# A change to a kernel

A Trainium2 kernel in raw Bass. Each change is traced through the code before it is run; then its result is given, and at the end why.

## The inputs

From the reference program:

~~~python
D_MODEL = 1024
BATCH = 1
SEQ = 256
DEPTH = 2
N_MIXERS = 2
EPS = 1e-6
ML_H = 4
ML_DV = 2 * D_MODEL // ML_H
ML_DQK = ML_DV // 2
ML_QK = ML_H * ML_DQK
ML_V = ML_H * ML_DV
ML_PROJ = 2 * ML_QK + 2 * ML_V + 2 * ML_H
ML_CHUNK = 64
CONV_K = 4
DA_DH = 64
DA_DV = 2 * DA_DH
DA_H = D_MODEL // DA_DV
DA_QK = DA_H * 2 * DA_DH
DA_PROJ = 2 * DA_QK + DA_H * DA_DV
DA_EPS = 1e-5
Q_BLOCK = 128
N_GROUPS = 4
EXPERTS_PER_GROUP = 8
N_EXPERTS = N_GROUPS * EXPERTS_PER_GROUP
TOP_K_IN_GROUP = 2
D_EXPERT = D_MODEL // 4
TOK_BLOCK = 128
kernel_name = 'hybrid_mlstm_diffattn_hmoe'
_drawn_inputs = setup_inputs
def setup_inputs(seed: int = 0) -> dict:
    key = jax.random.key(seed)
    ks = jax.random.split(key, 32)
    n_a = (DEPTH + 1) // 2
    n_b = DEPTH // 2
    D = D_MODEL
    def nrm(k, shape, scale):
        return jax.random.normal(k, shape, jnp.float32) * scale
    return {
        'x': nrm(ks[0], (BATCH, SEQ, D), 1.0),
        'norm_mix': 1.0 + nrm(ks[1], (DEPTH, D), 0.01),
        'norm_ffn': 1.0 + nrm(ks[2], (DEPTH, D), 0.01),
        'ml_w_in': nrm(ks[3], (n_a, D, ML_PROJ), D ** -0.5),
        'ml_conv': nrm(ks[4], (n_a, CONV_K, 2 * ML_QK), 0.5),
        'ml_b_i': nrm(ks[5], (n_a, ML_H), 0.1),
        'ml_b_f': jnp.linspace(3.0, 6.0, ML_H)[None, :] + nrm(ks[6], (n_a, ML_H), 0.01),
        'ml_norm': 1.0 + nrm(ks[7], (n_a, ML_V), 0.01),
        'ml_w_out': nrm(ks[8], (n_a, ML_V, D), ML_V ** -0.5),
        'da_w_in': nrm(ks[9], (n_b, D, DA_PROJ), D ** -0.5),
        'da_lq1': nrm(ks[10], (n_b, DA_DH), 0.1),
        'da_lk1': nrm(ks[11], (n_b, DA_DH), 0.1),
        'da_lq2': nrm(ks[12], (n_b, DA_DH), 0.1),
        'da_lk2': nrm(ks[13], (n_b, DA_DH), 0.1),
        'da_norm': 1.0 + nrm(ks[14], (n_b, DA_DV), 0.01),
        'da_w_out': nrm(ks[15], (n_b, DA_H * DA_DV, D), (DA_H * DA_DV) ** -0.5),
        'moe_w_group': nrm(ks[16], (DEPTH, D, N_GROUPS), D ** -0.5),
        'moe_b_group': nrm(ks[17], (DEPTH, N_GROUPS), 0.01),
        'moe_w_expert': nrm(ks[18], (DEPTH, D, N_EXPERTS), D ** -0.5),
        'moe_b_expert': nrm(ks[19], (DEPTH, N_EXPERTS), 0.01),
        'moe_w_gu': nrm(ks[20], (DEPTH, N_EXPERTS, D, 2 * D_EXPERT), D ** -0.5),
        'moe_w_down': nrm(ks[21], (DEPTH, N_EXPERTS, D_EXPERT, D), D_EXPERT ** -0.5),
        'final_norm': 1.0 + nrm(ks[22], (D,), 0.01),
    }
def setup_inputs(seed=0):
    import zlib
    import numpy as np
    out = dict(_drawn_inputs(seed))
    spreads = {}
    factors = {'ml_b_i': 64.0,
     'ml_norm': 12.755,
     'da_lq1': 6.59,
     'da_norm': 31.059,
     'moe_b_group': 26.403,
     'moe_b_expert': 10.792,
     'final_norm': 30.831,
     'norm_ffn': 6.371}
    for name, (base, spread) in spreads.items():
        noise = np.random.default_rng([zlib.crc32(name.encode()), seed]).standard_normal(out[name].shape)
        drawn = base * np.exp(spread * noise) if base else spread * noise
        out[name] = __import__('jax').numpy.asarray(drawn.astype(out[name].dtype))
    for name, factor in factors.items():
        out[name] = (out[name] * factor).astype(out[name].dtype)
    return out
~~~

## The kernel

This version passes the check below. Parts that the changes do not touch are left out, as marked.

~~~python
import math
from collections import deque
from contextlib import ExitStack
import concourse.bass as bass
from concourse import mybir
F32 = mybir.dt.float32
F32R = mybir.dt.float32r
BF16 = mybir.dt.bfloat16
I32 = mybir.dt.int32
U32 = mybir.dt.uint32
ALU = mybir.AluOpType
ACT = mybir.ActivationFunctionType
AX_X = mybir.AxisListType.X
P = 128
D = 1024
T = 256
NT = T // P
DC = D // P
# ... lines 19 to 28 left out
DVA = 128
# ... lines 30 to 40 left out
RING = 14
# ... lines 42 to 46 left out
CH = 512
BUFS = 4
# ... lines 49 to 54 left out
VALUE_BANK = (7, 7, 2, 3, 4, 4, 5, 5)
VALUE_COL = (0, 0, 0, 0, 0, 256, 0, 256)
# ... lines 57 to 97 left out
        self.slot, self.col, self.first = slot, col, first
# ... lines 99 to 136 left out
    places, prior = [], []
# ... lines 138 to 157 left out
C_DAN = C_MLN + VC
N_COLS = C_DAN + 1
def program(nc, x, norm_mix, norm_ffn, ml_w_in, ml_conv, ml_b_i, ml_b_f, ml_norm, ml_w_out,
# ... lines 161 to 163 left out
    with ExitStack() as ctx:
        def sb(name, shape, dt=F32):
            return ctx.enter_context(nc.sbuf_tensor(name, shape, dt))
        def sem(name):
            return ctx.enter_context(nc.semaphore(name))
        ring = sb("ring", [P, RING, UNIT])
        xres = sb("xres", [P, NT, D])
        x_at = -(-nc.sbuf_base // 32) * 32
        xTh = sb("xTh", [P, DC, T], F32R)
        xTl = sb("xTl", [P, DC, T], F32R)
# ... lines 174 to 179 left out
        big = sb("big", [P, 12 * 1024])
# ... lines 181 to 188 left out
        xn = big[:, 6144:8192].rearrange("p (i d) -> p i d", i=NT)
        w_row = big[:, 11264:11264 + XS].rearrange("p (o s) -> p o s", o=1)
        wk = sb("wk", [P, 2304])
# ... lines 192 to 208 left out
        keys_t = wk[0:E, 1440:1472]
# ... lines 210 to 222 left out
        lam_in = wk[:, 0:4 * DH].rearrange("p (n k) -> p n k", n=4)
        lam_x = wk[:, 4 * DH:6 * DH].rearrange("p (n k) -> p n k", n=2)
        ident = sb("ident", [P, P])
# ... lines 226 to 236 left out
        par_rows = sb("par_rows", [N_COLS, P])
        par = sb("par", [P, N_COLS])
        g_mix = sb("g_mix", [P, 2, DC])
        g_ffn = sb("g_ffn", [P, 2, DC])
        w_gate = sb("w_gate", [P, DC, 2 * HM])
# ... lines 242 to 248 stand in the diff
        hit = wh[:, 0:2, :]
        hit_1 = wl[:, 2:4, :]
        yh = wh[:, 0, :]
        yl = wh[:, 1, :]
        gT = wk[0:2 * HM, 2048:2048 + T]
# ... lines 254 to 263 left out
        st = sb("st", [P, 64])
# ... lines 265 to 272 left out
        rt = wk[:, 1024:1024 + 6 * NT * E].rearrange("p (n i e) -> p n i e", n=6, i=NT)
        asg = wk[:, 1472:1472 + NT * E // 2].bitcast(BF16).rearrange("p (i e) -> p i e", i=NT)
        zeros = sb("zeros", [P, E])
        rank_w = sb("rank_w", [P, E])
        ps = ctx.enter_context(nc.psum_tensor("ps", [P, 8, 512], F32))
        unit_loaded = [sem(f"unit_loaded{i}") for i in range(RING + SPARE)]
        h_made = sem("h_made")
        l_made = sem("l_made")
        chunk_used = sem("chunk_used")
# ... lines 282 to 311 left out
        xh_ready = sem("xh_ready")
        xl_ready = sem("xl_ready")
# ... lines 314 to 323 left out
        xs_dve = sem("xs_dve")
        x_loaded = sem("x_loaded")
        rms_diag_made = sem("rms_diag_made")
# ... lines 327 to 333 stand in the diff
        act_warm = sem("act_warm")
        warm_ready = sem("warm_ready")
        out_made = sem("out_made")
# ... lines 337 to 342 left out
        par_loaded = sem("par_loaded")
        consts_loaded = sem("consts_loaded")
        tables_made = sem("tables_made")
        pool_step = sem("pool_step")
        par_T = sem("par_T")
        par_ready = sem("par_ready")
# ... lines 349 to 353 left out
        xn_T = sem("xn_T")
# ... lines 355 to 399 left out
        wm_in = ml_w_in[0].rearrange("(p c) n -> p c n", c=DC)
# ... lines 401 to 403 left out
        def unit(u):
            p = PLACE[u]
            if p < RING:
                return ring[:, p, :]
            if p - RING == CHUNKS:
                return w_unit[:, :]
            if p - RING >= ROUNDED:
                return x_units[:, p - RING - ROUNDED, :]
            return big[:, SPARE_COL[p - RING]:SPARE_COL[p - RING] + UNIT]
        def loaded(u):
# ... lines 414 to 419 stand in the diff
            if spare == ROUNDED:
                sp.wait_ge(xnl_ready, NT * (layer + 1))
                sp.wait_ge(rounded_used, layer + 1)
            elif spare == RESIDUAL:
                sp.wait_ge(gath_mm, DC * (layer + 1))
            elif spare == CHUNKS:
                sp.wait_ge(chunk_used, 4 * (SPLIT0["da_out"] + U_DA_OUT if layer else SPLIT0["da_in"]))
            elif spare:
                sp.wait_ge(y_T, VC // 2 + HA // 2 * layer)
            elif layer:
                sp.wait_ge(apv, HA)
            else:
                sp.wait_ge(pv_mm, HM)
        def slot_free(sp, u):
# ... lines 434 to 436 left out
            if n in SPARE_AT[layer]:
                spare_free(sp, layer, SPARE_AT[layer].index(n))
            if old is None:
                return
            for stage, u0, n in MIX:
                if u0 <= old < u0 + n:
                    sp.wait_ge(l_made, 4 * (SPLIT0[stage] + old - u0 + 1))
# ... lines 444 to 446 left out
            sp.wait_ge(gu_mm if k < 2 else y_mm, layer * N_PART + LAST_PART[slot] + 1)
        @block.sync
        def _(sp):
            def load(u, src, shape):
                slot_free(sp, u)
                dst = unit(u).rearrange("p (c n) -> p c n", c=shape)
                sp.dma_start(dst, src).then_inc(loaded(u), 16)
            def load_in(u0, w, blocks, u_block=0):
                for n, nb in enumerate(blocks):
                    for k in range(2):
                        load(u0 + 2 * (u_block + n) + k, w[:, 4 * k:4 * k + 4, nb * CH:(nb + 1) * CH], 4)
            def load_out(u0, w, units):
                for k in range(units):
                    load(u0 + k, w[:, 2 * k:2 * k + 2, :], 2)
            def moe(layer):
# ... lines 462 to 465 left out
                def choose(slot):
                    kind = SLOTS[slot][0]
                    sp.wait_ge(experts_known if kind == "rank" else over_known, layer + 1)
                    at = SLOT_COL[slot]
                    chosen[slot] = (sp.value_load(expert_of[0:1, at:at + 1], min_val=0, max_val=E - 1),
                                    sp.value_load(used[0:1, at:at + 1], min_val=0, max_val=1))
                for n, (slot, j) in enumerate(UNITS_IN_ORDER):
# ... lines 473 to 476 left out
                    if kind == "kept":
                        src = gu[k, :, 4 * j:4 * j + 4, :] if j < 2 else dn[k, :, :, :]
                        load(u, src, src.shape[1])
# ... lines 480 to 483 left out
                    slot_free(sp, u)
                    src = gu[bass.ds(e, 1), :, 4 * j:4 * j + 4, :] if j < 2 else dn[bass.ds(e, 1), :, :, :]
                    sp.dma_start(unit(u).rearrange("p (c n) -> p c n", c=src.shape[2]),
                                 src.rearrange("e p c f -> p (e c) f"), cond=any_left).then_inc(loaded(u), 16)
            for i in range(NT):
# ... lines 489 to 495 stand in the diff
            for layer in range(2):
                sp.dma_start(w_rout[:, layer, :, E:], moe_w_group[layer].rearrange("(p c) g -> p c g", c=DC)).then_inc(consts_loaded, 16)
                sp.dma_start(w_rout[:, layer, :, 0:E], moe_w_expert[layer].rearrange("(p c) g -> p c g", c=DC)).then_inc(consts_loaded, 16)
                for i in range(NT):
                    sp.dma_start(b_rout[:, layer, i, E:], moe_b_group[layer:layer + 1, :].to_broadcast([P, G])).then_inc(consts_loaded, 16)
                    sp.dma_start(b_rout[:, layer, i, 0:E], moe_b_expert[layer:layer + 1, :].to_broadcast([P, E])).then_inc(consts_loaded, 16)
            for n, src in enumerate((da_lq1, da_lk1, da_lq2, da_lk2)):
                sp.dma_start(lam_in[:, n, :], src.to_broadcast([P, DH])).then_inc(consts_loaded, 16)
            load_in(0, wm_in, range(RING // 2, U_ML_IN // 2), RING // 2)
            load_out(U0_ML_OUT, wm_out, U_ML_OUT)
            moe(0)
            load_in(U0_DA_IN, wd_in, DA_BLOCKS)
            load_out(U0_DA_OUT, wd_out, U_DA_OUT)
            moe(1)
            last = max(u for u in range(U_ALL) if PLACE[u] == RING)
            slot, k = UNITS_IN_ORDER[last - U0_MOE1]
            sp.wait_ge(gu_mm if k < 2 else y_mm, N_PART + LAST_PART[slot] + 1)
            sp.dma_start(g_fin, final_norm.rearrange("(o d) -> o d", o=1).to_broadcast([P, D])).then_inc(g_fin_loaded, 16)
            for i in range(NT):
                for half in range(2):
                    sp.wait_ge(out_ready, 2 * i + half + 1)
                    cols = slice(half * 512, (half + 1) * 512)
                    sp.dma_start(out[0, i * P:(i + 1) * P, cols], xn[:, i, cols]).then_inc(out_stored, 16)
            sp.wait_ge(out_stored, 16 * 2 * NT)
        @block.gpsimd
        def _(pool):
            pool.dma_start(par_rows[C_CONV:C_MLN, :], ml_conv[0].rearrange("j (c p) -> (j c) p", p=P)).then_inc(par_loaded, 16)
            pool.dma_start(par_rows[C_MLN:C_DAN, :], ml_norm[0].rearrange("(c p) -> c p", p=P)).then_inc(par_loaded, 16)
            pool.dma_start(par_rows[C_DAN:N_COLS, :], da_norm).then_inc(par_loaded, 16)
            nc.gpsimd.memset(warm_in[:], 1.0).then_inc(warm_ready, 1)
            steps = [0]
            def done(ins):
                steps[0] += 1
                ins.then_inc(pool_step, 1)
                pool.wait_ge(pool_step, steps[0])
# ... lines 531 to 591 left out
        def _(act):
# ... lines 593 to 595 left out
                    act.wait_ge(act_warm, warmed[0])
                nc.scalar.activation(warm_out[:], warm_in[:], func).then_inc(act_warm, 1)
                warmed[0] += 1
# ... lines 599 to 605 stand in the diff
                nc.scalar.activation(st[:, 4:6], st[:, 2:4], ACT.Sqrt).then_inc(root_ready, NT)
            def last_norm():
                warm(ACT.Sqrt)
                for i in range(NT):
# ... lines 610 to 620 stand in the diff
                    act.wait_ge(chunk_used, ch - (BUFS - 1))
                nc.scalar.copy(wh[:, c % BUFS, :], src).then_inc(h_made, 1)
            def first_h(u0, ch0, n=BUFS):
                unit_is_there(act, u0)
                for c in range(n):
                    make_h(ch0 + c, c, unit(u0)[:, c * CH:(c + 1) * CH])
            def output(u0, ch0, chunks, T0, n, g_cols, ahead, between):
                def pair(b):
                    act.wait_ge(y_T, T0 // 2 + b + 1)
                    for c in (2 * b, 2 * b + 1):
                        nc.scalar.mul(xTh[:, c % DC, :], ps[:, 4 + b % 4, c % 2 * T:(c % 2 + 1) * T], g_cols(c)).then_inc(yh_ready, 1)
# ... lines 632 to 635 left out
                for c in range(BUFS, 2 * chunks):
                    if c % 4 == 0:
                        unit_is_there(act, u0 + c // 4)
                    make_h(ch0 + c, c, unit(u0 + c // 4)[:, c % 4 * CH:(c % 4 + 1) * CH])
                    if c % 2 and ahead <= (c - 1) // 2 < 4:
                        pair((c - 1) // 2)
# ... lines 642 to 648 stand in the diff
                    make_h(ch0 + 8 * nb + c, c, unit(u)[:, c % 4 * CH:(c % 4 + 1) * CH])
                    if nb and c in AFTER:
                        after(nb - 1, AFTER.index(c))
            act.wait_ge(warm_ready, 1)
            warm(ACT.Sqrt)
# ... lines 654 to 665 stand in the diff
                    act.wait_ge(chunk_used, 8 * (nb + 1))
                    if c >= 2:
                        act.wait_ge(qk_ready, c - 1)
                    w = par[:, C_CONV + (TAPS - 1) * QC + c:C_CONV + (TAPS - 1) * QC + c + 1]
                    nc.scalar.mul(conv_u[:, c % 2, :], ps[:, c % 8, 0:T], w).then_inc(conv_tap, 1)
# ... lines 671 to 673 left out
                if nb >= 4 and k % 2 == 0:
                    b, i = (nb - 4) % 4, k // 2
                    act.wait_ge(chunk_used, 8 * (nb + 1))
                    src = ps[:, (2 * b + i) % 8, :]
                    if nb < 8:
                        nc.scalar.copy(v_sb[:, i, b * DV:(b + 1) * DV], src).then_inc(vo_read, 1)
# ... lines 680 to 686 stand in the diff
                if nb == 6:
                    act.wait_ge(gate_pre, 1)
                    nc.scalar.activation(gr[:, 2, :], gr[:, 1, :], ACT.Exp, scale=-1.0).then_inc(act_step, 1)
                    act.wait_ge(act_step, 1)
                    nc.scalar.activation(gr[:, 3, :], gr[:, 2, :], ACT.Ln, bias=1.0).then_inc(gate_exp, 1)
                if nb == 8:
                    act.wait_ge(gate_rows, 1)
                    nc.scalar.activation(gr[:, 7, :], gr[:, 6, :], ACT.Exp, scale=-1.0).then_inc(gate_emt, 1)
# ... lines 695 to 700 left out
            for k in range(4):
                ml_after(11, k)
            first_h(U0_ML_OUT, 4 * SPLIT0["ml_out"])
            warm(ACT.Sqrt)
            def head_squares_ml(h):
                for k in range(2 * h, 2 * h + 2):
# ... lines 707 to 709 left out
                    nc.scalar.activation(iota, ps[:, 4 + k % 4, :], ACT.Square, scale=st[:, 48 + k:49 + k],
# ... lines 711 to 722 left out
            def experts(layer, first_two):
                n0 = layer * N_PART
                def window(n, at=None):
# ... lines 726 to 734 left out
                    nc.scalar.copy(xw[:, n % 2, :, :], Xs[:, :, bass.ds(at, PART_W)]).then_inc(xw_ready, 1)
                def y_high(n):
                    act.wait_ge(y_mm, n0 + n + 1)
                    nc.scalar.copy(y_rows(yh, n), y_sum(n)).then_inc(yh_made, 1)
# ... lines 739 to 743 left out
                for n in range(N_PART):
# ... lines 745 to 747 left out
                    nc.scalar.copy(upper, ps[64:128, 4 + n % 2, 0:256]).then_inc(upper_copied, 1)
# ... lines 749 to 757 left out
            def moe(layer):
                n = 2 * layer + 1
                warm(ACT.Sqrt)
                for i in range(NT):
                    act.wait_ge(res_done, 4 * (n - 1) + 2 * (i + 1))
                    nc.scalar.activation(sq_out, xres[:, i, :], ACT.Square, accum_out=st[:, i:i + 1]).then_inc(squares, 1)
                    act.wait_ge(res_T, 4 * layer + 2 * i + 2)
                    nc.scalar.copy(xrT[:, 4:8, i * P:(i + 1) * P], ps[:, 5 + 2 * i, :].rearrange("p (c t) -> p c t", c=4)).then_inc(xrT_act, 1)
# ... lines 766 to 768 left out
                    nc.scalar.mul(xnh[:, i, :], xres[:, i, :], st[:, 6 + i:7 + i]).then_inc(xnh_ready, 1)
# ... lines 770 to 779 left out
                for c in range(0, DC, 2):
                    act.wait_ge(gath_mm, DC * layer + c + 1)
                    nc.scalar.mul(Xs[:, c, 0:NPOS], ps[:, c, :], g_ffn[:, layer, c:c + 1]).then_inc(xs_act, 1)
# ... lines 783 to 804 left out
            def keep_turned(h):
                act.wait_ge(aw_T, h + 1)
                nc.scalar.copy(awT[h], ps[:, 6, 0:384]).then_inc(awT_ready, 1)
# ... lines 808 to 815 left out
            def values_kept(b, i):
                act.wait_ge(chunk_used, 4 * SPLIT0["da_in"] + 8 * (b + 5))
                act.wait_ge(rms_mix, NT)
                nc.scalar.mul(vA[:, i, b * 512:(b + 1) * 512], ps[:, 4 + i, :], st[:, 6 + i:7 + i]).then_inc(vo_read, 1)
# ... lines 820 to 851 left out
            def pair_h(b):
                act.wait_ge(y_T, VC // 2 + b + 1)
                for c in (2 * b, 2 * b + 1):
                    nc.scalar.mul(xTh[:, c, :], ps[:, PAIR_BANK[b], c % 2 * T:(c % 2 + 1) * T], lam_s[:, 6:7]).then_inc(yh_ready, 1)
# ... lines 856 to 878 left out
        def _(dve):
# ... lines 880 to 884 left out
            def both_squares(n):
                dve.wait_ge(squares, NT * (n + 1))
                nc.vector.tensor_scalar(st[:, 2:4], st[:, 0:2], 1.0 / D, EPS, ALU.mult, ALU.add).then_inc(ms_ready, NT)
            def both_rms(n):
# ... lines 889 to 900 stand in the diff
                    nc.vector.tensor_scalar(st[:, 2 + i:3 + i], st[:, i:i + 1], 1.0 / D, EPS, ALU.mult, ALU.add).then_inc(ms_ready, 1)
                    dve.wait_ge(root_ready, NT * 4 + i + 1)
                    done(nc.vector.reciprocal(st[:, 6 + i:7 + i], st[:, 4 + i:5 + i]))
                    dve.wait_ge(g_fin_loaded, 16)
                    for half in range(2):
# ... lines 906 to 919 stand in the diff
                                               scalar=g_mix[:, 1, c:c + 1], in1=xTh[:, c, :].bitcast(F32),
                                               op0=ALU.mult, op1=ALU.subtract).then_inc(xl_ready, 1)
            def make_l(ch, c, src):
                dve.wait_ge(h_made, ch + 1)
                b = c % BUFS
                nc.vector.tensor_tensor(wl[:, b, :], src, wh[:, b, :].bitcast(F32), ALU.subtract).then_inc(l_made, 1)
            def first_l(u0, ch0, n=BUFS):
                for c in range(n):
                    make_l(ch0 + c, c, unit(u0)[:, c * CH:(c + 1) * CH])
            def output(u0, ch0, chunks, T0, n, g_cols, ahead, between):
                def pair(b):
                    dve.wait_ge(yh_ready, T0 + 2 * b + 2)
                    for c in (2 * b, 2 * b + 1):
                        nc.vector.scalar_tensor_tensor(out=xTl[:, c % DC, :], in0=ps[:, 4 + b % 4, c % 2 * T:(c % 2 + 1) * T],
                                                       scalar=g_cols(c), in1=xTh[:, c % DC, :].bitcast(F32),
                                                       op0=ALU.mult, op1=ALU.subtract).then_inc(yl_ready, 1)
# ... lines 936 to 939 left out
                for c in range(BUFS, 2 * chunks):
                    make_l(ch0 + c, c, unit(u0 + c // 4)[:, c % 4 * CH:(c % 4 + 1) * CH])
                    if c % 2 and ahead <= (c - 1) // 2 < 4:
                        pair((c - 1) // 2)
                    if c % 4 == 3 and c // 4 + 3 < chunks // 2:
# ... lines 945 to 951 stand in the diff
            def split_small(h, l, w):
                done(nc.vector.tensor_copy(h, w))
                nc.vector.tensor_tensor(l, w, h.bitcast(F32), ALU.subtract).then_inc(small_split, 1)
            def add_out(i, half):
                sl = xres[:, i, half * 512:(half + 1) * 512]
                nc.vector.tensor_tensor(sl, sl, ps[:, 2 * i + half, :], ALU.add).then_inc(res_done, 1)
            def low_rows(layer, i):
                dve.wait_ge(xnh_ready, NT * layer + i + 1)
                nc.vector.scalar_tensor_tensor(out=xnl[:, i, :], in0=xres[:, i, :], scalar=st[:, 6 + i:7 + i], in1=xnh[:, i, :].bitcast(F32),
                                               op0=ALU.mult, op1=ALU.subtract).then_inc(xnl_ready, 1)
            def router_input(layer, chunks_done):
# ... lines 963 to 966 left out
                def mean_square(i):
                    dve.wait_ge(squares, NT * n + i + 1)
                    nc.vector.tensor_scalar(st[:, 2 + i:3 + i], st[:, i:i + 1], 1.0 / D, EPS, ALU.mult, ALU.add).then_inc(ms_ready, 1)
# ... lines 970 to 986 left out
            def residual(n, signal, count):
                for i in range(NT):
                    for half in range(2):
                        dve.wait_ge(signal, count)
                        sl = xres[:, i, half * 512:(half + 1) * 512]
                        sl = sl.rearrange("p (q d) -> p q d", q=2)
# ... lines 993 to 1017 stand in the diff
                c = 4 * nb + k
                u = conv_u[:, c % 2, :]
                src = ps[:, c % 8, 0:T]
                dve.wait_ge(conv_tap, c + 1)
                for tap in range(TAPS - 2, -1, -1):
                    lag = TAPS - 1 - tap
                    w = par[:, C_CONV + tap * QC + c:C_CONV + tap * QC + c + 1]
# ... lines 1025 to 1028 left out
                    else:
                        ins.then_inc(conv_done, 1)
                if c == 0:
# ... lines 1032 to 1038 stand in the diff
                        scaled = nc.vector.tensor_tensor(w_rout[:, layer, :, :], w_rout[:, layer, :, :],
                                                         g_ffn[:, layer, :].rearrange("p (c o) -> p c o", o=1).to_broadcast([P, DC, LOGITS]), ALU.mult)
                    scaled.then_inc(small_split, 1)
                    for n in range(2):
                        nc.vector.tensor_tensor_reduce(out=lam_x[:, n, :], in0=lam_in[:, 2 * n, :], in1=lam_in[:, 2 * n + 1, :],
                                                       scale=1.0, scalar=0.0, op0=ALU.mult, op1=ALU.add,
                                                       accum_out=lam_s[:, n:n + 1]).then_inc(lam_p, 1)
                if nb == 5:
                    dve.wait_ge(lam_e, 1)
                    done(nc.vector.tensor_tensor(lam_s[:, 4:5], lam_s[:, 3:4], lam_s[:, 2:3], ALU.subtract))
                    done(nc.vector.tensor_scalar(lam_s[:, 5:6], lam_s[:, 4:5], -LAMBDA_INIT, None, ALU.add))
                    done(nc.vector.tensor_scalar(lam_s[:, 6:7], par[:, C_DAN:C_DAN + 1], 1.0 - LAMBDA_INIT, None, ALU.mult))
# ... lines 1051 to 1057 left out
                if nb == 7:
                    dve.wait_ge(gate_exp, 1)
                    done(nc.vector.scalar_tensor_tensor(out=gr[:, 4, :], in0=gr[:, 4, :], scalar=0.0, in1=gr[:, 3, :],
                                                        op0=ALU.min, op1=ALU.subtract))
                    done(nc.vector.memset(gr[:, 3, :], 0.0))
                    done(nc.vector.tensor_tensor_scan(gr[:, 2, :], gr[:, 4, :], gr[:, 3, :], 0.0, ALU.add, ALU.add))
                    done(nc.vector.tensor_tensor(gr[:, 5, :], gr[:, 0, :], gr[:, 2, :], ALU.subtract))
# ... lines 1065 to 1118 left out
            def columns(bank, layer, lo, hi, made, known):
# ... lines 1120 to 1125 left out
                first = nc.vector.tensor_scalar(first_at[:, own], col_pos[0:1, own], -1.0, None, ALU.add)
                if known is experts_known:
                    first.then_inc(firsts_known, 1)
# ... lines 1129 to 1144 left out
            def experts(layer):
# ... lines 1146 to 1176 left out
                def y_low(n):
                    dve.wait_ge(yh_made, n0 + n + 1)
                    nc.vector.tensor_tensor(y_rows(yl, n), y_sum(n), y_rows(yh, n).bitcast(F32),
                                            ALU.subtract).then_inc(yl_made, 1)
# ... lines 1181 to 1199 left out
            def moe(layer):
# ... lines 1201 to 1232 left out
                nc.vector.tensor_tensor(st[:, 26:28], top[:, 1, :, 1], top[:, 1, :, 0], ALU.subtract).then_inc(ediff, 1)
# ... lines 1234 to 1272 left out
                done(nc.vector.tensor_tensor(per(FROM), per(CNT), per(LEFT), ALU.subtract))
# ... lines 1274 to 1284 left out
                done(nc.vector.tensor_tensor(st[:, 24:26], st[:, 16:18], st[:, 26:28], ALU.subtract))
                done(nc.vector.tensor_copy(gate_h[:], st[:, 24:28]))
                nc.vector.tensor_tensor(gate_l[:], st[:, 24:28], gate_h[:].bitcast(F32), ALU.subtract).then_inc(gates_known, 1)
# ... lines 1288 to 1292 left out
                done(nc.vector.tensor_scalar(per(OVER), per(LEFT), per(CAP), 0.0, ALU.subtract, ALU.max))
# ... lines 1294 to 1300 left out
            for b in range(DC // 2):
                if b < 2:
                    for c in (2 * b, 2 * b + 1):
                        make_l(4 * SPLIT0["da_in"] + c, c, unit(U0_DA_IN)[:, c * CH:(c + 1) * CH])
                raw_l(2 * b)
# ... lines 1306 to 1311 stand in the diff
                                        rms_row, ALU.mult).then_inc(qk_ready, 1)
            def maxima(h):
                k = 4 * (h % 2)
# ... lines 1315 to 1319 left out
            def combine(h):
# ... lines 1321 to 1325 left out
                for i in range(NT):
                    seg = slice(i * P, (2 * i + 1) * P)
# ... lines 1328 to 1330 left out
            def head_out_att(h):
                dve.wait_ge(apv, h + 1 if h < 4 else h // 2 * 2 + 2)
                for i in range(NT):
                    mul = nc.vector.tensor_scalar(og[:, i, h * DVA:(h + 1) * DVA], ps[:, VALUE_BANK[h], VALUE_COL[h] + i * P:VALUE_COL[h] + (i + 1) * P],
                                                  att_r[:, h, 2 * i:2 * i + 1], None, ALU.mult)
                mul.then_inc(apv_read, 1)
# ... lines 1337 to 1340 left out
            def half_out(half):
# ... lines 1342 to 1344 left out
                for i in range(NT):
                    o = og[:, i, half * HA // 2 * DVA:(half + 1) * HA // 2 * DVA].rearrange("p (h v) -> p h v", h=HA // 2)
                    r = st[:, 40 + HA * i + half * HA // 2:40 + HA * i + (half + 1) * HA // 2].rearrange("p (h o) -> p h o", o=1)
# ... lines 1348 to 1354 stand in the diff
                at = g - AHEAD
                if at == 28:
                    for h in VALUES_AT[at]:
                        head_out_att(h)
                make_l(4 * SPLIT0["da_in"] + 8 * nb + c, c, unit(U0_DA_IN + 2 * nb + c // 4)[:, c % 4 * CH:(c % 4 + 1) * CH])
# ... lines 1360 to 1372 left out
            def out_l(c):
                make_l(ch0 + c, c, unit(U0_DA_OUT + c // 4)[:, c % 4 * CH:(c % 4 + 1) * CH])
            def pair_l(b):
                dve.wait_ge(yh_ready, VC + 2 * b + 2)
                for c in (2 * b, 2 * b + 1):
                    nc.vector.scalar_tensor_tensor(out=xTl[:, c, :], in0=ps[:, PAIR_BANK[b], c % 2 * T:(c % 2 + 1) * T],
                                                   scalar=lam_s[:, 6:7], in1=xTh[:, c, :].bitcast(F32),
                                                   op0=ALU.mult, op1=ALU.subtract).then_inc(yl_ready, 1)
# ... lines 1381 to 1404 left out
        def _(pe):
            def split_mm(dst, lhs, rhs, start, stop):
# ... lines 1407 to 1420 stand in the diff
                return xTh[:, c, i * P:(i + 1) * P], xTl[:, c, i * P:(i + 1) * P]
            def w_chunk(ch, cols=slice(0, CH)):
                return wh[:, ch % BUFS, cols], wl[:, ch % BUFS, cols]
# ... lines 1424 to 1430 stand in the diff
                    for cc in range(4):
                        mm = split_mm(ps[:, (nb % 2) * 4 + cc, 0:T], w_chunk(ch, slice(cc * P, (cc + 1) * P)), x_c, c == 0, c == DC - 1)
                        if nb == 0 and cc == 0:
                            pe.matmul(ps[:, 0, T:2 * T], wg_h[:, c, :], x_c[0], start=False, stop=False, skip_group_check=True)
# ... lines 1435 to 1440 stand in the diff
                for c in range(DC):
                    ch = ch0 + 8 * nb + c
                    pe.wait_ge(l_made, ch + 1)
                    for i in range(NT):
                        mm = split_mm(ps[:, bank + i, :], x_tile(c, i), w_chunk(ch), c == 0, c == DC - 1)
# ... lines 1446 to 1482 left out
            def turn_residual(layer, i):
                pe.wait_ge(res_done, 8 * layer + 2 * (i + 1))
                for c in range(DC):
                    mm = pe.transpose(ps[:, 4 + 2 * i + c // 4, c % 4 * P:(c % 4 + 1) * P], xres[:, i, c:D:DC], ident[:])
# ... lines 1487 to 1501 stand in the diff
                pe.wait_ge(vo_read, 12)
                pe.wait_ge(gate_rows, 1)
                pe.wait_ge(gate_emt, 1)
                for i in range(NT):
                    for k, row in enumerate((5, 7)):
                        mm = pe.transpose(ps[:, 3, (2 * i + k) * HM:(2 * i + k + 1) * HM], gr[:, row, i * P:(i + 1) * P], ident[0:HM, 0:HM])
                mm.then_inc(gate_cols_mm, 1)
                for h in range(HM):
                    mm = pe.matmul(ps[:, h // 2, (h % 2) * T:(h % 2 + 1) * T], ident[0:HM, h:h + 1].to_broadcast([HM, P]), gr[:, 1, :], start=True, stop=True)
# ... lines 1511 to 1574 left out
            def experts(layer):
                n0, u0 = layer * N_PART, (U0_MOE0, U0_MOE1)[layer]
                opened = set()
                def gate_up(n):
# ... lines 1579 to 1582 left out
                    for c in range(DC):
# ... lines 1584 to 1586 left out
                        cols = unit(u)[:, c % 4 * CH:(c % 4 + 1) * CH].rearrange("p (g h f) -> p h g f", g=2, h=2)
# ... lines 1588 to 1592 left out
                def turn_a(n):
# ... lines 1594 to 1596 left out
                    pe.transpose(ps[:, 6, 0:2 * PART_W], a_sb[:, n % 2, :], ident[0:64, 0:64]).then_inc(a_T, 1)
# ... lines 1598 to 1639 left out
                def position_row():
                    pe.wait_ge(pos_known, layer + 1)
                    for k in range(2):
                        for i in range(NT):
                            mm = pe.matmul(ps[:, 2, k * T + i * P:k * T + (i + 1) * P], st[:, 56 + 2 * k + i:57 + 2 * k + i].to_broadcast([P, P]), ident[:],
                                           start=True, stop=True)
                    mm.then_inc(pos_mm, 1)
                for n in range(N_PART + 2):
# ... lines 1648 to 1658 left out
                    if n == N_PART:
                        down(n - 1)
                    if n >= 2:
# ... lines 1662 to 1670 stand in the diff
                        if c == 0:
                            pe.wait_ge(xrT_dve, NT * layer + i + 1)
                        if c == 4:
# ... lines 1674 to 1682 left out
                idle_products(10)
# ... lines 1684 to 1688 left out
                idle_products(8)
                for i in range(NT):
                    pe.wait_ge(hit_ready, 2 * layer + i + 1)
                    pe.wait_ge(xnh_ready, NT * layer + i + 1)
                    for c in range(DC):
                        mm = pe.matmul(ps[:, c, :], xnh[:, i, c:D:DC], hit[:, i, :], start=(i == 0), stop=False)
                mm.then_inc(rounded_used, 1)
                pe.wait_ge(xnl_ready, NT * (layer + 1))
                for c in range(DC):
                    for i in range(NT):
                        mm = pe.matmul(ps[:, c, :], xnl[:, i, c:D:DC], hit[:, i, :], start=False, stop=(i == NT - 1))
# ... lines 1700 to 1713 left out
            def a_scores(h):
# ... lines 1715 to 1717 left out
                for i in range(NT):
                    for c in range(2):
                        bank = ps[:, 2 - 2 * (h % 2) + c, :]
# ... lines 1721 to 1724 left out
                        mm = pe.matmul(bank[:, hi - P:hi], ident_b[:], neg_qk[:], start=False, stop=True, skip_group_check=True)
                mm.then_inc(asc_mm, 1)
            def turn_probs(h):
# ... lines 1728 to 1730 left out
                for n in range(3):
                    mm = pe.transpose(ps[:, 6, n * P:(n + 1) * P], ew[:, h % 2, 0, n * P:(n + 1) * P], ident[:])
# ... lines 1733 to 1744 left out
            def project_half_banks(nb, c):
                ch = 4 * SPLIT0["da_in"] + 8 * nb + c
                if nb == 0:
                    pe.wait_ge(xl_ready, DC + c + 1)
                pe.wait_ge(l_made, ch + 1)
                for cc in range(4):
                    dst = ps[:, QK_BANK[nb] + cc // 2, cc % 2 * T:(cc % 2 + 1) * T]
                    lhs = w_chunk(ch, slice(cc * P, (cc + 1) * P))
                    pe.matmul(dst, lhs[0], xTh[:, c, :], start=(c == 0 and cc % 2 == 0), stop=False, skip_group_check=True)
                    pe.matmul(dst, lhs[1], xTh[:, c, :], start=False, stop=False, skip_group_check=True)
                    mm = pe.matmul(dst, lhs[0], xTl[:, c, :], start=False, stop=(c == DC - 1), skip_group_check=True)
# ... lines 1756 to 1762 stand in the diff
                nb, c = 2 + g // 8, g % 8
                ch = 4 * SPLIT0["da_in"] + 8 * nb + c
                if g in SCORES_AT:
# ... lines 1766 to 1790 left out
            output(1, 4 * SPLIT0["da_out"], HA, VC, lambda dst, c, i: pe.transpose(dst, og[:, i, c * P:(c + 1) * P], ident[:]), da_before,
# ... lines 1792 to 1811 left out
~~~

## The check

Each version is built for the chip and then run in the instruction-level simulator with its race detector on. The run must end, and the outputs must be finite and agree with the reference within bounds. A version can fail by a data race, a semaphore race, a deadlock, NaN or inf, wrong values, a read of memory that it has not written, or a refusal by the build. The simulator fills memory that was never written with NaN and refuses most reads of bytes that still belong to an earlier tile.

## Change 1, to the kernel above

~~~diff
--- before.py
+++ after.py
@@ -242,7 +242,7 @@
         wg_h, wg_l = wg[:, 0, :, :], wg[:, 1, :, :]
         rms_diag = wk[:, 1536:1792].rearrange("p (i t) -> p i t", i=NT)
         rms_row = wk[:, 1792:2048]
-        x_fit = wk[:, 512:1536].rearrange("p (b t) -> p b t", b=4)
+        sq_first = big[:, 10240:12288].rearrange("p (i d) -> p i d", i=NT)
         xnh = xTh[:, :, :].rearrange("p c t -> p (c t)").rearrange("p (i d) -> p i d", i=NT)
         xnl = xTl[:, :, :].rearrange("p c t -> p (c t)").rearrange("p (i d) -> p i d", i=NT)
         g_fin = big[:, SPARE_COL[0]:SPARE_COL[0] + D]
@@ -327,7 +327,10 @@
         rms_row_mm = sem("rms_row_mm")
         rms_row_made = sem("rms_row_made")
         rms_mix = sem("rms_mix")
-        x_scaled = sem("x_scaled")
+        x_scaled_act = sem("x_scaled_act")
+        x_scaled_dve = sem("x_scaled_dve")
+        x_T = sem("x_T")
+        first_half_loaded = sem("first_half_loaded")
         g_mix_loaded = sem("g_mix_loaded")
         w_gate_loaded = sem("w_gate_loaded")
         conv_tap = sem("conv_tap")
@@ -414,6 +417,10 @@
             return unit_loaded[PLACE[u]]
         def unit_is_there(eng, u):
             eng.wait_ge(loaded(u), 16 * NTH[u])
+        def x_pair(t, i, b):
+            return t[:, i, :].rearrange("p (q c) -> p q c", c=DC)[:, :, 2 * b:2 * b + 2]
+        def x_turned(c, cols=slice(0, T)):
+            return ps[:, 4 + c % 4, c // 4 * T + cols.start:c // 4 * T + cols.stop]
         block = ctx.enter_context(nc.Block())
         MIX = [("ml_in", 0, U_ML_IN), ("ml_out", U0_ML_OUT, U_ML_OUT), ("da_in", U0_DA_IN, U_DA_IN), ("da_out", U0_DA_OUT, U_DA_OUT)]
         def spare_free(sp, layer, spare):
@@ -489,7 +496,11 @@
                 sp.dma_start(xres[:, i, :], x[0, i * P:(i + 1) * P, :]).then_inc(x_loaded, 16)
             sp.dma_start(g_mix[:], norm_mix.rearrange("l (p c) -> p l c", c=DC)).then_inc(g_mix_loaded, 16)
             sp.dma_start(w_gate[:], wm_in[:, :, U_ML_IN // 2 * 512:]).then_inc(w_gate_loaded, 16)
-            load_in(0, wm_in, range(RING // 2))
+            first = unit(0).rearrange("p (c n) -> p c n", c=4)
+            sp.dma_start(first[:, 0:2, :], wm_in[:, 0:2, 0:CH]).then_inc(first_half_loaded, 16)
+            sp.dma_start(first[:, 2:4, :], wm_in[:, 2:4, 0:CH]).then_inc(loaded(0), 16)
+            load(1, wm_in[:, 4:8, 0:CH], 4)
+            load_in(2, wm_in, range(1, RING // 2))
             sp.dma_start(b_i[:], ml_b_i.rearrange("o h -> h o")).then_inc(consts_loaded, 16)
             sp.dma_start(b_f[:], ml_b_f.rearrange("o h -> h o")).then_inc(consts_loaded, 16)
             sp.dma_start(g_ffn[:], norm_ffn.rearrange("l (p c) -> p l c", c=DC)).then_inc(consts_loaded, 16)
@@ -599,7 +610,7 @@
             def square(n, i):
                 if n:
                     act.wait_ge(res_done, 4 * (n - 1) + 2 * (i + 1))
-                nc.scalar.activation(xn[:, i, :], xres[:, i, :], ACT.Square,
+                nc.scalar.activation(xn[:, i, :] if n else sq_first[:, i, :], xres[:, i, :], ACT.Square,
                                      accum_out=st[:, i:i + 1]).then_inc(squares, 1)
             def both_roots(n):
                 act.wait_ge(ms_ready, NT * (n + 1))
@@ -610,11 +621,13 @@
                     square(4, i)
                     act.wait_ge(ms_ready, NT * 4 + i + 1)
                     nc.scalar.activation(st[:, 4 + i:5 + i], st[:, 2 + i:3 + i], ACT.Sqrt).then_inc(root_ready, 1)
+            def scaled(b):
+                nc.scalar.mul(x_pair(xn, 0, b), x_pair(xres, 0, b), st[:, 6:7]).then_inc(x_scaled_act, 1)
             def scaled_h(c):
-                act.wait_ge(x_scaled, c + 1)
-                nc.scalar.copy(xTh[:, c, :], x_fit[:, c % 4, :]).then_inc(xh_ready, 1)
+                act.wait_ge(x_T, c + 1)
+                nc.scalar.mul(xTh[:, c, :], x_turned(c), g_mix[:, 0, c:c + 1]).then_inc(xh_ready, 1)
             def raw_h(c):
-                act.wait_ge(xn_T, DC // 2 + c // 2 + 1)
+                act.wait_ge(xn_T, c // 2 + 1)
                 nc.scalar.mul(xTh[:, c, :], ps[:, 4 + c // 2, c % 2 * T:(c % 2 + 1) * T], g_mix[:, 1, c:c + 1]).then_inc(xh_ready, 1)
             def make_h(ch, c, src):
                 if ch >= BUFS:
@@ -642,7 +655,7 @@
                     if c % 4 == 3 and c // 4 + 3 < chunks // 2:
                         pair(c // 4 + 3)
             def split_block(u0, ch0, nb, after):
-                for c in range(BUFS if nb == 0 else 0, DC):
+                for c in range(DC):
                     u = u0 + 2 * nb + c // 4
                     if c % 4 == 0:
                         unit_is_there(act, u)
@@ -654,12 +667,26 @@
             act.wait_ge(x_loaded, 16 * NT)
             square(0, 0)
             both_roots(0)
+            act.wait_ge(first_half_loaded, 16)
+            make_h(0, 0, unit(0)[:, 0:CH])
+            act.wait_ge(rms_mix, 1)
+            scaled(0)
+            scaled(1)
+            act.wait_ge(g_mix_loaded, 16)
+            scaled_h(0)
+            scaled_h(1)
+            make_h(1, 1, unit(0)[:, CH:2 * CH])
+            scaled(2)
+            scaled_h(2)
             unit_is_there(act, 0)
-            make_h(0, 0, unit(0)[:, 0:CH])
-            for c in range(DC):
+            make_h(2, 2, unit(0)[:, 2 * CH:3 * CH])
+            scaled(3)
+            scaled_h(3)
+            make_h(3, 3, unit(0)[:, 3 * CH:4 * CH])
+            unit_is_there(act, 1)
+            for c in range(4, DC):
                 scaled_h(c)
-                if c + 1 < BUFS:
-                    make_h(c + 1, c + 1, unit(0)[:, (c + 1) * CH:(c + 2) * CH])
+                make_h(c, c, unit(1)[:, c % 4 * CH:(c % 4 + 1) * CH])
             def ml_after(nb, k):
                 c = 4 * nb + k
                 if nb < 4:
@@ -680,7 +707,8 @@
                     else:
                         nc.scalar.activation(og[:, i, b * DV:(b + 1) * DV], src, ACT.Sigmoid).then_inc(vo_read, 1)
             for nb in range(12):
-                split_block(0, 0, nb, ml_after)
+                if nb:
+                    split_block(0, 0, nb, ml_after)
                 if nb == 4:
                     act.wait_ge(lam_p, 2)
                     nc.scalar.activation(lam_s[:, 2:4], lam_s[:, 0:2], ACT.Exp).then_inc(lam_e, 1)
@@ -889,12 +917,13 @@
                 dve.wait_ge(root_ready, NT * (n + 1))
                 nc.vector.reciprocal(st[:, 6:8], st[:, 4:6]).then_inc(rms_mix, 1)
                 dve.wait_ge(rms_mix, n // 2 + 1)
+            def make_rms_diag():
                 for i in range(NT):
                     nc.vector.tensor_scalar(rms_diag[:, i, :], ident[:], st[:, 6 + i:7 + i], None, ALU.mult).then_inc(rms_diag_made, 1)
-            def make_rms_row(n, bank):
-                dve.wait_ge(rms_row_mm, n // 2 + 1)
+            def make_rms_row(bank):
+                dve.wait_ge(rms_row_mm, 1)
                 nc.vector.tensor_copy(rms_row, ps[:, bank, 0:T]).then_inc(rms_row_made, 1)
-                dve.wait_ge(rms_row_made, n // 2 + 1)
+                dve.wait_ge(rms_row_made, 1)
             def last_norm():
                 for i in range(NT):
                     dve.wait_ge(squares, NT * 4 + i + 1)
@@ -906,14 +935,12 @@
                         cols = slice(half * 512, (half + 1) * 512)
                         nc.vector.scalar_tensor_tensor(out=xn[:, i, cols], in0=xres[:, i, cols], scalar=st[:, 6 + i:7 + i],
                                                        in1=g_fin[:, cols], op0=ALU.mult, op1=ALU.mult).then_inc(out_ready, 1)
-            def scaled(c):
-                if c >= 4:
-                    dve.wait_ge(xl_ready, c - 3)
-                nc.vector.scalar_tensor_tensor(out=x_fit[:, c % 4, :], in0=ps[:, 4 + c // 2, c % 2 * T:(c % 2 + 1) * T], scalar=g_mix[:, 0, c:c + 1],
-                                               in1=rms_row, op0=ALU.mult, op1=ALU.mult).then_inc(x_scaled, 1)
+            def scaled(b):
+                nc.vector.tensor_scalar(x_pair(xn, 1, b), x_pair(xres, 1, b), st[:, 7:8], None, ALU.mult).then_inc(x_scaled_dve, 1)
             def scaled_l(c):
                 dve.wait_ge(xh_ready, c + 1)
-                nc.vector.tensor_tensor(xTl[:, c, :], x_fit[:, c % 4, :], xTh[:, c, :].bitcast(F32), ALU.subtract).then_inc(xl_ready, 1)
+                nc.vector.scalar_tensor_tensor(out=xTl[:, c, :], in0=x_turned(c), scalar=g_mix[:, 0, c:c + 1],
+                                               in1=xTh[:, c, :].bitcast(F32), op0=ALU.mult, op1=ALU.subtract).then_inc(xl_ready, 1)
             def raw_l(c):
                 dve.wait_ge(xh_ready, DC + c // 2 * 2 + 2)
                 nc.vector.scalar_tensor_tensor(out=xTl[:, c, :], in0=ps[:, 4 + c // 2, c % 2 * T:(c % 2 + 1) * T],
@@ -945,7 +972,7 @@
                         pair(c // 4 + 3)
                 router_input(n // 2, ch0 + 2 * chunks)
             def split_block(u0, ch0, nb, after):
-                for c in range(BUFS if nb == 0 else 0, DC):
+                for c in range(DC):
                     make_l(ch0 + 8 * nb + c, c, unit(u0 + 2 * nb + c // 4)[:, c % 4 * CH:(c % 4 + 1) * CH])
                     if nb and c in AFTER:
                         after(nb - 1, AFTER.index(c))
@@ -993,25 +1020,28 @@
                         add = ps[:, 2 * half:2 * half + 2, i * 256:(i + 1) * 256]
                         nc.vector.tensor_tensor(sl, sl, add, ALU.add).then_inc(res_done, 1)
             dve.wait_ge(x_loaded, 16 * NT)
-            nc.vector.tensor_tensor_reduce(out=xn[:, 1, :], in0=xres[:, 1, :], in1=xres[:, 1, :], scale=1.0, scalar=0.0,
+            nc.vector.tensor_tensor_reduce(out=sq_first[:, 1, :], in0=xres[:, 1, :], in1=xres[:, 1, :], scale=1.0, scalar=0.0,
                                            op0=ALU.mult, op1=ALU.add, accum_out=st[:, 1:2]).then_inc(squares, 1)
             both_squares(0)
+            dve.wait_ge(par_T, 1)
+            nc.vector.tensor_copy(par[:], ps[:, 1, 0:N_COLS]).then_inc(par_ready, 1)
+            both_rms(0)
+            scaled(0)
+            scaled(1)
+            make_l(0, 0, unit(0)[:, 0:CH])
             dve.wait_ge(w_gate_loaded, 16)
             dve.wait_ge(wg_zero, 2)
             split_small(wg_h[:, :, 0:2 * HM], wg_l[:, :, 0:2 * HM], w_gate[:])
-            dve.wait_ge(pool_step, 2)
-            both_rms(0)
-            dve.wait_ge(par_T, 1)
-            nc.vector.tensor_copy(par[:], ps[:, 1, 0:N_COLS]).then_inc(par_ready, 1)
-            make_rms_row(0, 0)
-            dve.wait_ge(g_mix_loaded, 16)
-            for c in range(DC):
-                if c % 2 == 0:
-                    dve.wait_ge(xn_T, c // 2 + 1)
+            scaled_l(0)
+            scaled_l(1)
+            make_l(1, 1, unit(0)[:, CH:2 * CH])
+            for c in (2, 3):
                 scaled(c)
-                if c < BUFS:
-                    make_l(c, c, unit(0)[:, c * CH:(c + 1) * CH])
                 scaled_l(c)
+                make_l(c, c, unit(0)[:, c * CH:(c + 1) * CH])
+            for c in range(4, DC):
+                scaled_l(c)
+                make_l(c, c, unit(1)[:, c % 4 * CH:(c % 4 + 1) * CH])
             def ml_after(nb, k):
                 if nb >= 4:
                     return
@@ -1032,7 +1062,8 @@
                     dve.wait_ge(gates_mm, 1)
                     nc.vector.tensor_copy(gT, ps[0:2 * HM, 0, T:2 * T]).then_inc(gates_copied, 1)
             for nb in range(12):
-                split_block(0, 0, nb, ml_after)
+                if nb:
+                    split_block(0, 0, nb, ml_after)
                 if nb == 3:
                     dve.wait_ge(consts_loaded, CONSTS)
                     for layer in range(2):
@@ -1306,6 +1337,7 @@
                 raw_l(2 * b + 1)
             both_squares(2)
             both_rms(2)
+            make_rms_diag()
             def da_after(nb, k):
                 dve.wait_ge(chunk_used, 4 * SPLIT0["da_in"] + 8 * (nb + 1))
                 nc.vector.tensor_tensor(qkT[:, 4 * DA_BLOCKS[nb] + k, :], ps[:, QK_BANK[nb] + k // 2, k % 2 * T:(k % 2 + 1) * T],
@@ -1348,7 +1380,7 @@
                     nc.vector.tensor_tensor(o, o, r.to_broadcast([P, HA // 2, DVA]), ALU.mult).then_inc(y_ready, 1)
             for nb in range(2):
                 if nb:
-                    make_rms_row(2, 7)
+                    make_rms_row(7)
                 split_block(U0_DA_IN, 4 * SPLIT0["da_in"], nb, da_after)
             for g in range(32):
                 nb, c = 2 + g // 8, g % 8
@@ -1407,14 +1439,23 @@
                 pe.matmul(dst, lhs[0], rhs[0], start=start, stop=False)
                 pe.matmul(dst, lhs[1], rhs[0], start=False, stop=False)
                 return pe.matmul(dst, lhs[0], rhs[1], start=False, stop=stop)
+            def idle_products(n):
+                for _ in range(n):
+                    pe.matmul(ps[:, 7, 0:P], ident[:], ident[:], start=True, stop=True)
+            def turn_scaled(c):
+                pe.wait_ge(x_scaled_act, c // 2 + 1)
+                pe.wait_ge(x_scaled_dve, c // 2 + 1)
+                for i in range(NT):
+                    mm = pe.transpose(x_turned(c, slice(i * P, (i + 1) * P)), xn[:, i, c:D:DC], ident[:])
+                mm.then_inc(x_T, 1)
             def turn_input(c, i):
                 col = (c % 2) * T + i * P
                 mm = pe.transpose(ps[:, 4 + c // 2, col:col + P], xres[:, i, c:D:DC], ident[:])
                 if i == NT - 1 and c % 2:
                     mm.then_inc(xn_T, 1)
-            def spread_rms(n, bank):
-                for i in range(NT):
-                    pe.wait_ge(rms_diag_made, NT * (n // 2) + i + 1)
+            def spread_rms(bank):
+                for i in range(NT):
+                    pe.wait_ge(rms_diag_made, i + 1)
                     mm = pe.matmul(ps[:, bank, i * P:(i + 1) * P], warm_in[:].to_broadcast([P, P]), rms_diag[:, i, :], start=True, stop=True)
                 mm.then_inc(rms_row_mm, 1)
             def x_tile(c, i):
@@ -1424,7 +1465,7 @@
             def project_T(ch0, nb, n):
                 for c in range(DC):
                     if nb == 0:
-                        pe.wait_ge(xl_ready, DC * (n // 2) + c + 1)
+                        pe.wait_ge(xl_ready, c + 1)
                     ch = ch0 + 8 * nb + c
                     pe.wait_ge(l_made, ch + 1)
                     x_c = xTh[:, c, :], xTl[:, c, :]
@@ -1435,6 +1476,8 @@
                             pe.matmul(ps[:, 0, T:2 * T], wg_l[:, c, :], x_c[0], start=False, stop=False, skip_group_check=True)
                             gates = pe.matmul(ps[:, 0, T:2 * T], wg_h[:, c, :], x_c[1], start=False, stop=(c == DC - 1), skip_group_check=True)
                     mm.then_inc(chunk_used, 1)
+                    if nb == 0 and c < 4:
+                        turn_scaled(c + 4)
                 if nb == 0:
                     gates.then_inc(gates_mm, 1)
             def project(ch0, nb, bank):
@@ -1487,15 +1530,12 @@
                     if c % 4 == 3:
                         mm.then_inc(res_T, 1)
             pe.wait_ge(pool_step, 2)
-            pe.wait_ge(x_loaded, 16 * NT)
-            for c in range(DC):
-                for i in range(NT):
-                    turn_input(c, i)
-                if c == 3:
-                    pe.wait_ge(par_loaded, 48)
-                    pe.transpose(ps[:, 1, 0:N_COLS], par_rows[:], ident[0:N_COLS, 0:N_COLS]).then_inc(par_T, 1)
-                    pe.wait_ge(warm_ready, 1)
-                    spread_rms(0, 0)
+            idle_products(8)
+            pe.wait_ge(par_loaded, 48)
+            pe.transpose(ps[:, 1, 0:N_COLS], par_rows[:], ident[0:N_COLS, 0:N_COLS]).then_inc(par_T, 1)
+            idle_products(10)
+            for c in range(4):
+                turn_scaled(c)
             pe.wait_ge(par_ready, 1)
             pe.wait_ge(small_split, 1)
             def gate_parts():
@@ -1662,9 +1702,6 @@
                         put(n - 2)
                     if 0 < n < N_PART:
                         down(n - 1)
-            def idle_products(n):
-                for _ in range(n):
-                    pe.matmul(ps[:, 7, 0:P], ident[:], ident[:], start=True, stop=True)
             def moe(layer):
                 def logits(i, lo, hi):
                     for c in range(lo, hi):
@@ -1756,7 +1793,7 @@
                 mm.then_inc(chunk_used, 1)
             for nb in range(2):
                 if nb:
-                    spread_rms(2, 7)
+                    spread_rms(7)
                 for c in range(DC):
                     project_half_banks(nb, c)
             for g in range(32):
~~~

### Trace

1. Hunks in order.
- `x_fit` goes; `sq_first` is `big[:, 10240:12288]`.
- `x_scaled` is replaced by `x_scaled_act`, `x_scaled_dve`, `x_T`, `first_half_loaded`.
- New views: `x_pair` (strided feature pairs) and `x_turned` (banks 4 to 7).
- Sync: unit 0 arrives as two DMAs on two semaphores; unit 1 and the rest follow.
- ACT: squares go to `sq_first`; scaling, `scaled_h` and block 0's `make_h` are interleaved; `raw_h` counts `xn_T` from 0; block 0 skips `split_block`.
- DVE: `make_rms_diag` is split from `both_rms`; `scaled` works on SBUF rows; `scaled_l` reads PSUM; `pool_step` and `g_mix_loaded` waits go.
- PE: `idle_products` moves up; `turn_scaled` is new; `spread_rms` remains only for layer 1; `x_loaded` and `warm_ready` waits go.

2. Loads. `first[:, 0:2, :]` fills columns 0:1024 of unit 0 and raises `first_half_loaded` to 16; `first[:, 2:4, :]` raises `loaded(0)` to 16. `load(1, wm_in[:, 4:8, 0:CH], 4)` is block 0, k=1. `load_in(2, ..., range(1, RING // 2))` gives u=2 for nb=1, up to u=13 for nb=6, the same mapping as before. Could ACT read the second half under the wrong semaphore? `make_h(0)` and `make_h(1)` take columns 0:1024 after the first wait; `make_h(2)` and `make_h(3)` follow `unit_is_there(act, 0)`. Chunks 4 to 7 follow `unit_is_there(act, 1)`. The refill of the slot waits on `l_made`, which comes after both DMA waits through ACT and DVE.

3. Layout. Weights use `(p c)`, so feature d = 8p + c. `x_pair(t, i, b)` takes c = 2b and 2b+1; `xn[:, i, c:D:DC]` reads feature 8p + c. For c=5, pair 2 is needed, and `c // 2 + 1` = 3 waits for the third increment on each scaling engine. Row tile 0 uses `st[:, 6:7]` on ACT, tile 1 `st[:, 7:8]` on DVE. Both halves of the row statistic are therefore applied before the transpose, and `g_mix` after it, per partition. The arithmetic equals the old product apart from rounding order.

4. Who makes `st[:, 6:8]` visible? `both_rms(0)` does `nc.vector.reciprocal(...).then_inc(rms_mix, 1)` and DVE waits for 1. ACT has `act.wait_ge(rms_mix, 1)` before `scaled(0)`. This matters on DVE too, since the Trainium skill's VectorE page says the pipeline drain does not protect a same-engine read after write; the wait does.

5. Progress by hand. PE does `idle_products(8)`, the parameter transpose, ten more products, then `turn_scaled(0..3)`, needing act and dve counts 1,1,2,2. ACT issues `scaled(0)`, `scaled(1)` before its first `scaled_h`; DVE issues both before `make_l(0)`. So `x_T` reaches 4. DVE waits `par_T` before `both_rms(0)`; that transpose needs only `par_loaded` and `pool_step`, no ring.
DVE then does `make_l(0)` (ACT's `make_h(0)` precedes `rms_mix`), the gate split, `scaled_l(0)`. PE product c=0 needs `xl_ready` 1, `l_made` 1, `par_ready` 1, `small_split` 1: all are reachable.

6. Middle and last trips. After product 0, `turn_scaled(4)` needs both scale counts at 3. ACT reaches `scaled(2)` after `make_h(1)`, DVE after `make_l(1)`; neither waits for `x_T` above 2 there. `turn_scaled(6)` needs 4: `scaled(3)` on ACT comes after `scaled_h(2)` (`x_T` 3) and DVE's after `make_l(2)`. ACT's `scaled_h(4)` waits `x_T` 5, issued after product 0. `make_h(4)` waits `chunk_used` 4-3 = 1. For c=7, `x_T` 8 follows product 3, and `make_h(7)` wants `chunk_used` 4. No cycle appears.

7. PSUM. `x_turned(0..3)` are columns 0:256 of banks 4..7, and 4..7 are columns 256:512 of the same banks. Could `turn_scaled(4)` write bank 4 while ACT or DVE still reads c=0? Disjoint columns would not help: a collision is per bank and quadrant. PE issued product 0 after `pe.wait_ge(xl_ready, c + 1)`; that count follows DVE's read, which follows `xh_ready` from ACT's read. Likewise product 3 (`xl_ready` 4) guards `turn_scaled(7)` in bank 7. ACT's `scaled_h(c)` and DVE's `scaled_l(c)` on one bank are ordered by `xh_ready`.

8. Other banks. Block 0's accumulators are banks 0 to 3, so transposes between its products do not disturb them. Block 1 opens banks 4 to 7 only after product 7, which required `xl_ready` 8, hence all reads done. The parameter copy from bank 1 precedes `pe.wait_ge(par_ready, 1)`. `idle_products` writes bank 7 before `turn_scaled(3)`, in PE program order, with no reader then.

9. Lifetime of `xn`. It is now read until `turn_scaled(7)`, issued before product 4. Block 0's conv work waits for `chunk_used` 8; TensorE matmuls finish in program order, so those transposes are done. All of `xn` is written by ACT (i=0) and DVE (i=1), four pairs covering eight features, before PE's counted reads.

10. `sq_first` at `big` 10240:12288: could it overlap something live at the start, such as `wg`, which Pool clears under `wg_zero`? The line that places `wg` is left out, as are several views of `big`. The printed user, `w_row`, belongs to the expert stage, far after. Spare unit loads wait for consumption events, long after `squares` has been met. Nothing printed shows a conflict.

11. Removed waits.
- `pool_step` on DVE: the first printed `ident` read is `make_rms_diag` in layer 1; DVE's `par_T` wait also follows PE's own `pool_step` wait.
- `g_mix_loaded` on DVE: `scaled_l` waits `xh_ready`, and ACT waited for the load before `scaled_h(0)`.
- `x_loaded` on PE: the rows now come through `x_scaled_*`; ACT and DVE waited for the load.
- `warm_ready` on PE: `warm_in` is read in layer 1 only, after ACT's wait and ACT-signalled work.

12. Layer 1 counts. `turn_input` now runs only there: four `xn_T` increments, and `raw_h` waits `c // 2 + 1`. `rms_diag_made` waits i+1, `rms_row_mm` and `rms_row_made` wait 1. `xh_ready` and `xl_ready` still gain 8 in layer 0, matching `DC + c + 1`. `rms_mix` still reaches 2.

13. Operands. `scaled_l` takes one PSUM tensor and one SBUF tensor, legal on VectorE; `raw_l` has the same form. `x_pair` keeps partitions in dim 0. Writing SBUF from `xres` is legal on both engines.

14. Forecast: a pass. The riskiest new access is `turn_scaled(c + 4)` into a bank whose other half ACT and DVE read; `pe.wait_ge(xl_ready, c + 1)` closes it. The residual risk is the unprinted placement around `sq_first`.

Verdict before the run: it passes the check (chance of passing: 85 in 100).

### Result

The version failed with a data race.

~~~text
RaceCondition: Single-core race (core 0)
READ(ring) without proper synchronization with prior op WRITE(ring) that updates unit_loaded13 to 176, but this READ only waited on unit_loaded13 >= 160. The prior op is SDMA packets on HWDGE queue of SP (qSPDynamicHW) engines 0,1,2,3,4,5,6,7,8,9,10,11,12,13,14,15 (#163 on engine 0).
Prior Instruction I-2236 :  SP DMACopy wait:S[l_made]>=132 out=[dt.float32@ring_set+26624:[[28672, 128], [1024, 2], [1, 1024]]] in=[dt.float32@in_da_w_out_dram_set+524288:[[1024, 128], [131072, 2], [1, 1024]]] queue=qSPDynamicHW mode=Copy oob_is_err=True cce_op=AluOpType.bypass single_packet=False ant_dge_precooked=True  update:S[unit_loaded13]+=16
Current Instruction I-6283 : ACT TensorCopy wait:S[chunk_used]>=125 out=[dt.float32r@wh_set:[[2048, 128], [1, 512]]] in=[dt.float32@ring_set+26624:[[28672, 128], [1, 512]]]  update:S[h_made]++1
~~~

## Trying a fix

ACT's read of `ring` at place 13 waits `chunk_used` >= 125, so `make_h` handles chunk 128. SP's refill waits `l_made` >= 132, which should mean that chunks 128 to 131 are split. Change 1 turned `range(BUFS if nb == 0 else 0, DC)` into `range(DC)` in both `split_block`s. Mixer 0 now skips block 0 there, but DVE's printed layer 1 loop still calls `split_block(U0_DA_IN, ..., nb, da_after)` with nb 0, after its `b < 2` loop made the first four chunks. ACT likely does the same in left-out lines. The first pass lifts `l_made` to 132, SP loads `da_w_out` and raises `unit_loaded13` to 176; ACT's second pass rereads the slot under 160. A repair must split each chunk once on each engine. Restoring both ranges does so, and keeps mixer 0's new order.

~~~diff
--- before.py
+++ after.py
@@ -656,5 +656,5 @@
                         pair(c // 4 + 3)
             def split_block(u0, ch0, nb, after):
-                for c in range(DC):
+                for c in range(BUFS if nb == 0 else 0, DC):
                     u = u0 + 2 * nb + c // 4
                     if c % 4 == 0:
@@ -973,5 +973,5 @@
                 router_input(n // 2, ch0 + 2 * chunks)
             def split_block(u0, ch0, nb, after):
-                for c in range(DC):
+                for c in range(BUFS if nb == 0 else 0, DC):
                     make_l(ch0 + 8 * nb + c, c, unit(u0 + 2 * nb + c // 4)[:, c % 4 * CH:(c % 4 + 1) * CH])
                     if nb and c in AFTER:
~~~

Mixer 0 never calls `split_block` with nb 0, so its eight explicit splits stand. Layer 1's block 0 again runs chunks 4 to 7 only, and `h_made` and `l_made` match the chunk numbers, so place 13 is refilled after its last read. The patch adds no count. What remains is a fault that the first one hid later in layer 1, such as in the `rms_diag` counts; those agree by hand, so a pass is likely. Chance of passing: 92 in 100.

The patched version passed the check.

The patched version passes, which bears out the repeat of da_in chunks 0 to 3; it was not run on a chip. Restoring both ranges cures the fault and gives up nothing of the change. The two hunks ran only together, so neither is proven alone. The ACT caller of layer 1 lies in left-out lines, as the try's "likely" says. Guarding the helpers' callers instead would mean editing those lines too.

## Why change 1 failed

The rule is the code's own: `l_made` and `h_made` count chunks, so each engine has to split every chunk once and in order. A wait such as `4 * (SPLIT0[stage] + old - u0 + 1)` in `slot_free` means "this unit is no longer read" only under that rule. Before the change, the skip of the first `BUFS` chunks in both helpers kept it for both mixers.

A chip would be harmed: the refill may land before the repeated read. Moreover `l_made` runs four ahead, so by the code PE's wait for chunk 4 (133) is met by the repeat of chunk 0 (not run).

The trace in hindsight. Step 1 recorded only "block 0 skips `split_block`", and no step visited the two `split_block` hunks or their callers in layer 1. Step 12, "Layer 1 counts", recounted `xn_T`, `rms_*`, `xh_ready` and `xl_ready` but not `h_made` or `l_made`. Step 2's "The refill of the slot waits on `l_made`" protects the slot only if `l_made` counts each chunk once. Step 14 forecast a pass and left only the placement of `sq_first` as a risk; both were wrong.

The printed DVE code was enough: counting `make_l` over layer 1's block 0 gives 12 increments of `l_made` for 8 chunks. The patched version has 8.

To carry over. When a shared helper loses a special case because one caller now skips it, go through every other caller and recount the semaphores the helper increments. Here layer 1's caller still relied on the skip.
